# A change to a kernel

A Trainium2 kernel in Tile. Each change is traced through the code before it is run; then its result is given, and at the end why.

## The inputs

From the reference program:

~~~python
D_MODEL = 1024
BATCH = 1
SEQ = 512
DEPTH = 1
GRID_W = 64
CTX_LEN = 256
N_ADA = 9
FFN_HIDDEN = 2816
D_HYENA = 512
HYENA_N_PROJ = 3
SHORT_CONV_W = 3
FILTER_EMB_BANDS = 16
FILTER_EMB_DIM = 1 + 2 * FILTER_EMB_BANDS
FILTER_HIDDEN = 64
FILTER_INNER = 2
FILTER_OUT_SCALE = 0.02 * FILTER_HIDDEN ** -0.5
DECAY_TARGET = 1e-2
FAST_DECAY_PCT = 0.3
SLOW_DECAY_PCT = 1.5
N_DIFF_HEADS = 4
DIFF_HEAD_DIM = 64
D_DIFF = N_DIFF_HEADS * 2 * DIFF_HEAD_DIM
D_MIX = D_HYENA + D_DIFF
D_IN = HYENA_N_PROJ * D_HYENA + 3 * D_DIFF
ROPE_BASE = 10000.0
Q_BLOCK = 128
RMS_EPS = 1e-6
SUBLN_EPS = 1e-5
kernel_name = 'hybrid_hyena_diffattn_dit_layer'
_drawn_inputs = setup_inputs
def setup_inputs(seed: int = 0) -> dict:
    key = jax.random.key(seed)
    ks = jax.random.split(key, 24)
    def nrm(k, shape, s):
        return s * jax.random.normal(k, shape, jnp.float32)
    return {
        'x': nrm(ks[0], (BATCH, SEQ, D_MODEL), 1.0),
        'c': nrm(ks[1], (BATCH, D_MODEL), 1.0),
        'ctx': nrm(ks[2], (BATCH, CTX_LEN, D_MODEL), 1.0),
        'c_ctx': nrm(ks[3], (D_MODEL,), 1.0),
        'ada_w': nrm(ks[4], (DEPTH, D_MODEL, N_ADA * D_MODEL), 0.5 * D_MODEL ** -0.5),
        'ada_b': nrm(ks[5], (DEPTH, N_ADA * D_MODEL), 0.01),
        'norm_g': 1.0 + nrm(ks[6], (DEPTH, 3, D_MODEL), 0.02),
        'ffn_w_gate': nrm(ks[7], (DEPTH, 2, D_MODEL, FFN_HIDDEN), D_MODEL ** -0.5),
        'ffn_w_up': nrm(ks[8], (DEPTH, 2, D_MODEL, FFN_HIDDEN), D_MODEL ** -0.5),
        'ffn_w_down': nrm(ks[9], (DEPTH, 2, FFN_HIDDEN, D_MODEL), FFN_HIDDEN ** -0.5),
        'w_in': nrm(ks[10], (DEPTH, D_MODEL, D_IN), D_MODEL ** -0.5),
        'w_out': nrm(ks[11], (DEPTH, D_MIX, D_MODEL), D_MIX ** -0.5),
        'hyena_conv_w': nrm(ks[12], (DEPTH, SHORT_CONV_W, HYENA_N_PROJ * D_HYENA), SHORT_CONV_W ** -0.5),
        'hyena_conv_b': nrm(ks[13], (DEPTH, HYENA_N_PROJ * D_HYENA), 0.01),
        'filt_w1': nrm(ks[14], (DEPTH, FILTER_EMB_DIM, FILTER_HIDDEN), FILTER_EMB_DIM ** -0.5),
        'filt_b1': nrm(ks[15], (DEPTH, FILTER_HIDDEN), 0.1),
        'filt_w_inner': nrm(ks[16], (DEPTH, FILTER_INNER, FILTER_HIDDEN, FILTER_HIDDEN), FILTER_HIDDEN ** -0.5),
        'filt_b_inner': nrm(ks[17], (DEPTH, FILTER_INNER, FILTER_HIDDEN), 0.1),
        'filt_sin_freq': 1.0 + nrm(ks[18], (DEPTH, FILTER_HIDDEN), 0.02),
        'filt_w_out': nrm(ks[19], (DEPTH, FILTER_HIDDEN, 2 * D_HYENA), FILTER_OUT_SCALE),
        'hyena_bias': nrm(ks[20], (DEPTH, D_HYENA), 1.0),
        'diff_lambda': nrm(ks[21], (DEPTH, 4, DIFF_HEAD_DIM), 0.1),
        'diff_subln_g': 1.0 + nrm(ks[22], (DEPTH, 2 * DIFF_HEAD_DIM), 0.02),
        'final_g': 1.0 + nrm(ks[23], (D_MODEL,), 0.02),
    }
def setup_inputs(seed=0):
    import zlib
    import numpy as np
    out = dict(_drawn_inputs(seed))
    spreads = {}
    factors = {'ada_b': 3.94,
     'norm_g': 5.761,
     'hyena_conv_b': 8.0,
     'filt_w1': 2.822,
     'filt_b1': 8.0,
     'filt_b_inner': 8.0,
     'filt_sin_freq': 8.0,
     'filt_w_out': 2.951,
     'diff_subln_g': 64.0,
     'final_g': 8.087,
     'diff_lambda': 8.0}
    for name, (base, spread) in spreads.items():
        noise = np.random.default_rng([zlib.crc32(name.encode()), seed]).standard_normal(out[name].shape)
        drawn = base * np.exp(spread * noise) if base else spread * noise
        out[name] = __import__('jax').numpy.asarray(drawn.astype(out[name].dtype))
    for name, factor in factors.items():
        out[name] = (out[name] * factor).astype(out[name].dtype)
    return out
~~~

## The kernel

This version passes the check below. Parts that the changes do not touch are left out, as marked.

~~~python
import math
import numpy as np
import concourse.bass as bass
import concourse.tile as tile
from concourse import mybir
from concourse.masks import make_identity
from concourse._compat import with_exitstack
from contextlib import ExitStack
F32 = mybir.dt.float32
F32R = mybir.dt.float32r
AF = mybir.ActivationFunctionType
ALU = mybir.AluOpType
AX = mybir.AxisListType
PSUM = bass.MemoryType.PSUM
P = 128
D = 1024
KT = D // P
TL = 512
TC = 256
TT = TL + TC
# ... lines 21 to 27 stand in the diff
NL = 512
HEADS = 4
# ... lines 30 to 36 stand in the diff
SMALL, ZONE_F = 2049, 7008
START = """
x P P A P x Apv Av Av M P R0g Av Apv R0v M R0v Agpv Bg x R0v R1 Agpv B Ev M Bg B Ap R1g R1 Bv f0 R0 f0 M Av R0
Av f0 R1gv f1 R1v f0 M Bv R0v f0 Agv f1 A A M M f1 R0g R1gv B R1 Agp f1 R0v Av R1v M f0 R1v f1 f1 R0 f1 f0 f0
R1v f1
"""
SIDE = (4, 2)
SCHEDULE = """
Gv Z G G Z G Z Z Z G Z Z Z G Cg I0 Dg I0 I1 T0 T0 I1 S0 Cg Dgv T0 C S0 C Cg C X0 S0 T1 T1 S1g X0 S0 T1 Y0 Q0
Y0 Q0v S1g X1 S1g K0 X1 V0v S1 V0v Y1 V0 Y1 K0 L s00 s00 s01 Q1 w00 s01 s02 w01 Q1g V1 a00 K1 s02 a00 s03 s03
w02 w03 a00 V1 K1 s10 V1 a01 s10 Q2 s11 w10 a01 a01 s11 Q2g K2 s12 w11 s12 s13 a10 K2 a10 a10 s13 w12 w13 s20
Q3g s20 J w20 s21 Q3 K3 a11 H0 a11 s21 w21 a11 K3v s30 s30 s31 H0g s31 a20 a20 w30 H0 a20 s22 H0 s22 w31 a30
s23 a30 s23 n00g n00 w22 w23 H0 n10 a30 H0g n20g n10g n20 H0 n30 s32 s32 n30 s33 a21 n00g n20 n30g a21 n10 s33
H0g w32 W0 W0g a21 W0g W0 W0 W0 W0g W0g w33 H1g H1g H1 a31 N0 N0g H1 N0g n01gv a31 a31 N0 H1g H1g N0 n21 N0
n11 H1 H1g n31 n01 F n21g n11 n31g n31v n01 Fg n11 n21v W1g W1 W1g W1 W1 W1g W1v W1g N1g N1g N1 Fv N1g N1v N1
# ... lines 52 to 61 left out
class Arena:
    def __init__(self, ap, words, zone=0):
        self.parts, self.clock = [(0, words, ap)], 0
        self.words, self.zone = words, zone
        self.free = [(0, words - zone, 0)] + ([(words - zone, words, 0)] if zone else [])
        self.low = words
# ... lines 68 to 75 left out
    def get(self, words, at=None):
        words = (words + 7) // 8 * 8
        small = words < SMALL and self.zone > 0
        best = None
        segs = self.free
        runs = []
        for s, e, t in segs:
            if runs and runs[-1][-1][1] == s:
                runs[-1].append((s, e, t))
            else:
                runs.append([(s, e, t)])
        for run in runs:
            lo, hi = run[0][0], run[-1][1]
            if hi - lo < words:
                continue
            for start in (lo, hi - words):
                t = max(tt for s, e, tt in run if s < start + words and e > start)
                inside = start >= self.words - self.zone and self.zone > 0
                key = (small != inside, hi - lo != words, t)
                if best is None or key < best[0]:
                    best = (key, start)
        if at is not None:
            cover = sum(max(0, min(e, at + words) - max(s, at)) for s, e, _ in segs)
            best = (None, at) if cover == words else None
        if best is None:
            raise MemoryError(f"arena: no {words} words in {segs}")
        a, b = best[1], best[1] + words
        rest = []
        for s, e, t in segs:
            if e <= a or s >= b:
                rest.append((s, e, t))
                continue
            if s < a:
                rest.append((s, a, t))
            if e > b:
                rest.append((b, e, t))
        self.free = sorted(rest)
        self.low = min(self.low, sum(e - s for s, e, _ in self.free))
        return Block(self, a, b)
    def put(self, *blocks):
        for b in blocks:
            ar = b.arena
            ar.clock += 1
            ar.free = sorted(ar.free + [(b.a, b.b, ar.clock)])
# ... lines 120 to 122 left out
    def v(self, *dims):
        n = math.prod(dims)
        assert n <= self.b - self.a
        ap = self.arena.view(self.a, self.a + n)
        if len(dims) == 1:
            return ap
        names = "abcde"[:len(dims)]
        kw = {x: d for x, d in zip(names[1:], dims[1:])}
        return ap.rearrange(f"p ({' '.join(names)}) -> p {' '.join(names)}", **kw)
class Ring:
    def __init__(self, arena, n, words):
        self.blocks = [arena.get(words) for _ in range(n)]
        self.i = 0
    def next(self):
        self.i += 1
        return self.blocks[(self.i - 1) % len(self.blocks)]
@with_exitstack
def dit_layer(ctx: ExitStack, tc: tile.TileContext, a, out):
    nc = tc.nc
    V, S, G, T = nc.vector, nc.scalar, nc.gpsimd, nc.tensor
    const = ctx.enter_context(tc.tile_pool(name="const", bufs=1))
    dram = ctx.enter_context(tc.tile_pool(name="dram", bufs=1, space=bass.MemoryType.DRAM))
    ps = ctx.enter_context(tc.tile_pool(name="ps", bufs=1, space=PSUM))
    def bank2(name):
        return ps.tile([P, 1024], F32, tag="two", name=name, bufs=2)
    def bank1(name):
        return ps.tile([P, 512], F32, tag="one", name=name, bufs=4)
# ... lines 150 to 169 left out
    hg = const.tile([P, 2, 2, KT], F32, name="hg")
    A = Arena(const.tile([P, ARENA_F], F32, name="arena_f"), ARENA_F, ZONE_F)
    R = Arena(const.tile([P, ARENA_R], F32R, name="arena_r"), ARENA_R)
    sL_b, sC_b = A.get(KT * TL), A.get(KT * TC)
    sL, sC = sL_b.v(KT, TL), sC_b.v(KT, TC)
    def s_seg(seg):
        t0, n, st = seg
        return sL[:, :, t0:t0 + n] if st == 0 else sC[:, :, t0 - TL:t0 - TL + n]
    r_raw, r_h, r_l = Ring(A, 2, 2048), Ring(R, 3, 1024), Ring(R, 3, 1024)
# ... lines 179 to 185 left out
    def split(hi, lo, src, eng=V):
        S.copy(hi, src)
        eng.tensor_tensor(out=lo, in0=src, in1=hi.bitcast(F32), op=ALU.subtract)
    def stream(src, width=1024):
        raw = r_raw.next()
        nc.sync.dma_start(raw.v(2 * width), src)
        res = []
        for c in range(2):
            h, l = r_h.next().v(width), r_l.next().v(width)
            split(h, l, raw.v(2, width)[:, c, :], aux["lo"])
            res.append((h, l))
        return res
    def mm3(out_, lh, ll, rh, rl, start, stop):
        T.matmul(out_, lh, rh, start=start, stop=False)
        T.matmul(out_, lh, rl, start=False, stop=False)
        T.matmul(out_, ll, rh, start=False, stop=stop)
    def finish_mods(j, st, src):
        s0 = PC["ada_b"][0] + 8 * j
        V.tensor_tensor(out=mod[:, st, j, :], in0=src, in1=prm[:, s0:s0 + 8], op=ALU.add)
# ... lines 205 to 210 left out
    def first_mods(ring, slots, rows):
        banks = []
        def products():
            for i in range(KT):
                t = bank1(f"ada_a{i}")
                banks.append(t)
                for c in range(2):
# ... lines 218 to 220 left out
                    terms = [(cs4, h), (cs4, l)]
                    if aux["plain"]:
                        terms = [(cs0, w)]
# ... lines 224 to 230 left out
        def places():
            for i in range(KT):
# ... lines 233 to 238 left out
                V.tensor_reduce(out=red, in_=t[:, 256:264].rearrange("p (j h s) -> p j s h", j=2, h=2),
                                axis=AX.X, op=ALU.add)
# ... lines 241 to 248 left out
    def ada_sum(j, st, acc):
        red_b = A.get(KT)
        red = red_b.v(KT)
        for half in range(2):
            pt = bank1(f"ada_ps{j}_{st}{half}")
            for n in range(4):
                T.transpose(pt[:, n * P:(n + 1) * P], acc[:, (4 * half + n) * P:(4 * half + n + 1) * P], ident)
            V.tensor_reduce(out=red[:, 4 * half:4 * half + 4], in_=pt.rearrange("p (n k) -> p n k", k=P),
                            axis=AX.X, op=ALU.add)
        finish_mods(j, st, red)
        A.put(red_b)
    def ada_steps(js):
        ring = Ring(A, 2, D)
        for j in js:
            streams = (0, 1) if j < 5 else (0,)
            acc_b = [A.get(D) for _ in streams]
            for k in range(KT):
                w = ring.next().v(D)
                nc.sync.dma_start(w, a["ada"][j - 2, :, k, :])
                for st in streams:
                    acc, sc = acc_b[st].v(D), cs[:, k, st:st + 1]
                    if k == 0:
# ... lines 271 to 282 stand in the diff
        r, t = rb.v(n), tb.v(n)
        e = eps_t[:, eps_col:eps_col + 1]
        S.activation(r, mean_ps, AF.Abs_reciprocal_sqrt, bias=e)
        V.scalar_tensor_tensor(out=t, in0=mean_ps, scalar=e, in1=r, op0=ALU.add, op1=ALU.mult)
        V.scalar_tensor_tensor(out=t, in0=t, scalar=-0.5, in1=r, op0=ALU.mult, op1=ALU.mult)
        V.scalar_tensor_tensor(out=r, in0=t, scalar=1.5, in1=r, op0=ALU.add, op1=ALU.mult)
        tmp.put(tb)
        return rb
    def rms_sum(seg, n_add=KT, tmp=A, eng=V):
        s, n = s_seg(seg), seg[1]
        acc_b, sq = tmp.get(n), [tmp.get(n) for _ in range(2)]
        S.activation(acc_b.v(n), s[:, 0, :], AF.Square)
        for k in range(1, KT):
            S.activation(sq[k % 2].v(n), s[:, k, :], AF.Square)
            if k < n_add:
                eng.tensor_tensor(out=acc_b.v(n), in0=acc_b.v(n), in1=sq[k % 2].v(n), op=ALU.add)
        return [acc_b] + (sq if n_add == KT else [sq[(KT - 1) % 2], sq[KT % 2]]), n_add
    def rms_rinv(seg, name, blocks, n_add, tmp=A):
        n = seg[1]
        m = bank1(f"ms_{name}")[:, :n]
        left = KT - n_add
# ... lines 304 to 307 left out
    def modulate(seg, nidx, uh, ul, k, y, rb):
        t0, n, st = seg
        sc, sh = gsc[:, st, nidx, k:k + 1], mod[:, st, 3 * nidx, k:k + 1]
        hi, lo = uh[:, k, t0:t0 + n], ul[:, k, t0:t0 + n]
        V.scalar_tensor_tensor(out=y, in0=s_seg(seg)[:, k, :], scalar=sc, in1=rb.v(n), op0=ALU.mult, op1=ALU.mult)
        S.activation(hi, y, AF.Identity, bias=sh)
# ... lines 314 to 318 left out
    def adaln(seg, nidx, u, name):
        n = seg[1]
        sums = rms_sum(seg)
# ... lines 322 to 352 left out
        V.tensor_tensor(out=lo, in0=t[1], in1=e, op=ALU.add)
        V.tensor_tensor(out=hi, in0=e, in1=t[1], op=ALU.subtract)
# ... lines 355 to 384 left out
    def filter_spectrum():
# ... lines 386 to 395 left out
        for half in range(2):
            for lt in range(4):
# ... lines 398 to 402 left out
                for d in range(2):
                    V.tensor_tensor(out=hd[:, d, :], in0=hp[:, d, :], in1=dec, op=ALU.mult)
                if lt == 0:
                    V.memset(hd[0:1, 1, :], 0.0)
                for i, op in enumerate((ALU.add, ALU.subtract)):
                    t = t_r.next().v(HC)
                    aux["ew"].tensor_tensor(out=t, in0=hd[:, 0, :], in1=hd[:, 1, :], op=op)
                    split(s_b[i][0].v(4, HC)[:, lt, :], s_b[i][1].v(4, HC)[:, lt, :], t)
                if half and lt == 3:
                    A.put(flt["h"], flt["w"], *dec_r.blocks, *hd_r.blocks, *t_r.blocks)
                yield
            for ft in range(2):
                t = dft_fwd(fw, lambda par, trig, m: [b.v(4, HC)[:, 2 * par + m, :] for b in s_b[trig]],
                            ft, [bank1(f"dft_k{half}{ft}{i}") for i in range(2)])
                sp_b = sp_r.next()
                sp = sp_b.v(2, 2 * HC)
                combine(t, sp[:, 0, :], sp[:, 1, :])
                nc.gpsimd.dma_start(kspec_d[half, ft], sp_b.v(4, HC))
# ... lines 421 to 457 stand in the diff
                split(ah[:, fi, :], al[:, fi, :], act)
                side(f0 + fi)
            if last:
                A.put(*act_b.blocks)
            def down(i, wh, wl, d, seg):
                t0, n, st = seg
                t = bank1(f"dn{idx}{g}{i}{d}")[:, :n]
                for f in range(nf):
                    mm3(t, wh[:, f, :], wl[:, f, :], ah[:, f, t0:t0 + n], al[:, f, t0:t0 + n], f == 0, f == nf - 1)
# ... lines 467 to 473 stand in the diff
                    wgt = stream(wsrc[dp], nf * P)
                    for d2 in range(2):
                        wh, wl = [w.rearrange("p (f d) -> p f d", f=nf) for w in wgt[d2]]
                        d = 2 * dp + d2
                        for i, seg in enumerate(segs):
                            down(i, wh, wl, d, seg)
                A.put(ah_b, al_b)
            else:
                A.put(*u_b)
                wd_b = [R.get(nf * D, wd_at + i * nf * D) for i in range(2)]
                wdh, wdl = [b.v(4, 2, nf, P) for b in wd_b]
                for dp in range(4):
                    raw = r_raw.next()
                    nc.sync.dma_start(raw.v(2 * nf * P), wsrc[dp])
                    split(wdh[:, dp], wdl[:, dp], raw.v(2, nf, P))
                after = before_last()
                for i, seg in enumerate(tail_segs):
                    for d in range(KT):
                        if i and d == 0:
                            yield
                        down(i, wdh[:, d // 2, d % 2], wdl[:, d // 2, d % 2], d, seg)
                        if i == len(tail_segs) - 1 and d == KT - 1:
                            A.put(ah_b, al_b, *wd_b)
                        if i:
# ... lines 498 to 503 stand in the diff
    split(cs4[:, :, 0:2], cs4[:, :, 2:4], cs)
    S.copy(cs0[:, :, 0:2], cs)
    u_b = [R.get(KT * TT, U_AT + i * KT * TT) for i in range(2)]
    uh, ul = u_b[0].v(KT, TT), u_b[1].v(KT, TT)
    spec = filter_spectrum()
    act_b = Ring(A, 2, TT)
    with tc.tile_pool(name="early", bufs=1) as early:
        E = Arena(early.tile([P, ARENA_R2], F32, name="arena_e"), ARENA_R2)
        ada_ring, rows = Ring(E, 3, 1024), Ring(E, 1, 256)
        spare = r_raw.blocks[1]
        ada_ring.blocks += [Block(A, spare.a + i * 1024, spare.a + (i + 1) * 1024) for i in range(2)]
        y_r = [Ring(E, 2, TL), Ring(E, 2, TC)]
        slots = [(r_h.blocks[2].v(1024), r_l.blocks[2].v(1024)), [b.v(KT * TT)[:, KT * TT - 1024:] for b in u_b]]
        first = {}
# ... lines 518 to 521 left out
            nc.sync.dma_start(sC, a["ctxT"])
            yield
        def first_norm(i):
            seg = (SEG_L, SEG_C)[i]
            sums = rms_sum(seg, tmp=E, eng=aux["ew"])
            yield
            rb = rms_rinv(seg, f"a{i}", *sums, tmp=E)
            yield
            for k in range(KT):
                y = y_r[i].next().v(seg[1])
# ... lines 532 to 538 stand in the diff
            for k in range(KT):
                for m in range(2):
                    if m not in first:
                        first[m] = bank2(f"gu0{m}")
                    wh, wl = first["w"][m]
                    mm3(first[m][:, t0:t0 + n], wh[:, k, :], wl[:, k, :], uh[:, k, t0:t0 + n], ul[:, k, t0:t0 + n],
                        k == 0, k == KT - 1)
                yield
        prods, places = first_mods(ada_ring, slots, rows)
        parts = {"x": load_x(), "A": prods, "M": places, "P": filter_mlp(), "R0": first_norm(0), "R1": first_norm(1),
                 "E": first_weights(), "f0": first_tile(0), "f1": first_tile(1), "B": spec}
        for word in START.split():
            take(parts, word)
        for name, g in parts.items():
            assert name == "B" or next(g, 0) == 0, name
    R.extend(ctx.enter_context(tc.tile_pool(name="late", bufs=1)).tile([P, ARENA_R2], F32R, name="arena_r2"),
# ... lines 555 to 582 stand in the diff
            mm3(pp, h[:, k, :], l[:, k, :], uh[:, k, t0:t0 + n], ul[:, k, t0:t0 + n], k == 0, k == KT - 1)
    yhy_d = dram.tile([4, P, TL], F32, name="yhy_d")
    def hy_tile(i, wgt, dst):
        t = bank1(f"hy_ps{i}")
        proj(t, wgt[0], wgt[1], 0, TL)
        w0 = PC["conv_w"][0]
        S.activation(dst, t, AF.Identity, scale=prm[:, w0 + 12 + i:w0 + 13 + i], bias=pc("conv_b", i))
        V.scalar_tensor_tensor(out=dst[:, 1:], in0=t[:, :TL - 1], scalar=prm[:, w0 + i:w0 + i + 1],
                               in1=dst[:, 1:], op0=ALU.mult, op1=ALU.add)
        V.scalar_tensor_tensor(out=dst[:, :TL - 1], in0=t[:, 1:], scalar=prm[:, w0 + 24 + i:w0 + 25 + i],
                               in1=dst[:, :TL - 1], op0=ALU.mult, op1=ALU.add)
    dft_b = {}
    def dft_load():
        for n, at in (("e", A_AT), ("o", A_AT + 4096), ("t", A_AT + 6144)):
            dft_b[n] = [R.get(1024, at), R.get(1024, at + 1024)]
        raw = r_raw.next()
        nc.sync.dma_start(raw.v(2048), a["dft"][0])
        for i, n in enumerate("eo"):
# ... lines 601 to 607 left out
    def hy_in(half):
# ... lines 609 to 611 left out
        for c2 in range(2):
            ct = 2 * half + c2
            x_b = [A.get(TL) for _ in range(2)]
            wgt = stream(a["win"][ct])
# ... lines 616 to 643 left out
    def hy_spec(half):
# ... lines 645 to 647 left out
        for ft in range(2):
# ... lines 649 to 654 left out
            t_b = A.get(4 * HC)
# ... lines 656 to 668 left out
    def hy_x0(half):
        wgt = stream(a["win"][4 + half])
# ... lines 671 to 714 left out
        V.tensor_tensor(out=x, in0=t, in1=rope[:, 0, :], op=ALU.mult)
        V.stream_shuffle(sw, raw, mask)
        aux["ew"].tensor_tensor(out=sw, in0=sw, in1=rope[:, 1, :], op=ALU.mult)
        V.tensor_tensor(out=x, in0=x, in1=sw, op=ALU.add)
        A.put(raw_b, sw_b)
    def qk(hd):
# ... lines 721 to 723 left out
        wgt = stream(a["win"][6 + hd])
# ... lines 725 to 737 left out
    def values(c):
# ... lines 739 to 741 left out
        wgt = [[w.rearrange("p (k f) -> p k f", k=4) for w in x] for x in res]
        for t2 in range(3):
            t = bank1(f"v_ps{c}{t2}").rearrange("p (a f) -> p a f", a=2)
            for tt in range(2 * t2, 2 * t2 + 2):
                for k in range(KT):
                    wh, wl = wgt[k // 4]
# ... lines 748 to 772 left out
        V.tensor_tensor(out=lp, in0=lam_in[:, :, 0, :], in1=lam_in[:, :, 1, :], op=ALU.mult)
        V.tensor_reduce(out=l8[:, 0:2], in_=lp, axis=AX.X, op=ALU.add)
        S.activation(l8[:, 2:4], l8[:, 0:2], AF.Exp)
        late["nlam"] = l8[:, 4:5]
        V.scalar_tensor_tensor(out=late["nlam"], in0=l8[:, 3:4], scalar=-LAM_INIT, in1=l8[:, 2:3],
                               op0=ALU.add, op1=ALU.subtract)
# ... lines 779 to 782 left out
    pr, zs = {}, {}
    def scores(hd, qt):
        z = zs[hd, qt] = late["z"].next().v(8)
        pr[hd, qt] = []
        for s in range(2):
            b = stk[hd][s].v(2048)
            qs, kh, kl = b[:, qt * P:(qt + 1) * P], b[:, TL:TL + TT], b[:, TL + TT:]
# ... lines 790 to 808 left out
        V.tensor_tensor(out=z[:, 3:4], in0=z[:, 3:4], in1=late["nlam"], op=ALU.mult)
# ... lines 810 to 816 left out
    def attend(hd, half):
# ... lines 818 to 820 left out
        for g in range(3):
# ... lines 822 to 828 left out
            ah, al = b.v(2, 512)[:, 0, :], b.v(2, 512)[:, 1, :]
# ... lines 830 to 850 left out
        T.matmul(m, ones_e, sq, start=True, stop=True)
# ... lines 852 to 854 left out
        V.tensor_tensor(out=sq, in0=rb.v(256), in1=o, op=ALU.mult)
# ... lines 856 to 859 left out
    def wo_evac(t, d, seg):
        dst = s_seg(seg)[:, d, :]
        V.scalar_tensor_tensor(out=dst, in0=t, scalar=mod[:, 0, 5, d:d + 1], in1=dst, op0=ALU.mult, op1=ALU.add)
# ... lines 863 to 872 left out
    def wo(group, half):
        seg = (SEG_A, SEG_B)[half]
# ... lines 875 to 878 left out
        for rw in range(2):
            res = stream(a["wout"][group, rw])
            for c, wgt in enumerate(res):
                wh, wl = [w.rearrange("p (d k f) -> p d k f", d=2, k=4) for w in wgt]
                for d2 in range(2):
                    d = 4 * rw + 2 * c + d2
                    t = bank1(f"wo{group}{half}{d}")[:, :256]
                    for k in range(4):
                        mm3(t, wh[:, d2, k, :], wl[:, d2, k, :], yh[:, k, :], yl[:, k, :], k == 0, k == 3)
                    wo_evac(t, d, seg)
                    if d == KT - 1 and group:
                        A.put(*yat[half])
                    elif d == KT - 1:
                        late["users"] -= 1
                        if not late["users"]:
                            A.put(*late["yhy"])
                    yield
    def norm2(half):
        if not half:
            late["u"] = [R.get(KT * TL, U_AT + i * KT * TL) for i in range(2)]
        yield from adaln((SEG_A, SEG_B)[half], 2, lambda: [b.v(KT, TL) for b in late["u"]], f"c{half}")
    def first_tiles():
        late["act"] = A.get(N_FIRST * TL)
        vh, vl = [b.v(KT, TL) for b in late["u"]]
# ... lines 903 to 909 stand in the diff
                    for k in range(KT):
                        mm3(t[:, m, :], wh[:, k, :], wl[:, k, :], vh[:, k, t0:t0 + n], vl[:, k, t0:t0 + n],
                            k == 0, k == KT - 1)
                yield
                S.activation(act, t[:, 0, :], AF.Silu)
                V.tensor_tensor(out=act, in0=t[:, 1, :], in1=act, op=ALU.mult)
                yield
    def norm_c():
        for i, _ in enumerate(adaln(SEG_C, 1, lambda: (uh, ul), "b1")):
# ... lines 919 to 921 left out
    parts = {"Z": rest, "G": adaln(SEG_L, 1, lambda: (uh, ul), "b0"), "D": dft_load(), "C": norm_c(), "L": lam_prep(), "J": yhy_load(), "F": first_tiles()}
    for i in range(2):
        parts.update({f"I{i}": hy_in(i), f"T{i}": hy_fwd(i), f"S{i}": hy_spec(i), f"X{i}": hy_x0(i),
                      f"Y{i}": hy_out(i), f"V{i}": values(i), f"H{i}": wo(0, i), f"W{i}": wo(1, i), f"N{i}": norm2(i)})
    for h in range(HEADS):
        parts.update({f"Q{h}": qk(h), f"K{h}": stack_qk(h)})
        for q in range(4):
            parts.update({f"s{h}{q}": scores(h, q), f"w{h}{q}": weights(h, q)})
        for i in range(2):
            parts.update({f"a{h}{i}": attend(h, i), f"n{h}{i}": head_norm(h, i)})
    words = SCHEDULE.split()
    last_u, last_q, last_w, last_a = (max(i for i, w in enumerate(words) if w[0] in ws) for ws in ("IXQV", "Q", "w", "a"))
    for i, word in enumerate(words):
        take(parts, word)
        if i == last_u:
            A.put(*u_b)
        if i == last_q:
            A.put(late["rope"])
        if i == last_w:
            A.put(*late["p"][1].blocks, *late["z"].blocks, late["lam"])
        if i == last_a:
            A.put(*late["p"][0].blocks, *late["a"])
    for name, g in parts.items():
        if name != "F":
# ... lines 946 to 951 stand in the diff
            n = seg[1]
            s = s_seg(seg)
            sums = rms_sum(seg, KT - i)
            yb = A.get(KT * n)
            y = yb.v(KT, n)
            for k in range(KT):
                if k % 4 == 1:
                    S.activation(y[:, k, :], s[:, k, :], AF.Copy, scale=pc("fg", k))
            rb = rms_rinv(seg, f"f{i}", *sums)
            for k in range(KT):
                if k % 4 == 1:
                    G.tensor_tensor(out=y[:, k, :], in0=y[:, k, :], in1=rb.v(n), op=ALU.mult)
                else:
                    V.scalar_tensor_tensor(out=y[:, k, :], in0=s[:, k, :], scalar=pc("fg", k), in1=rb.v(n),
                                           op0=ALU.mult, op1=ALU.mult)
                if k % 4 == 3:
                    nc.sync.dma_start(out[i, k // 4], y[:, k - 3:k + 1, :])
# ... lines 969 to 975 stand in the diff
def _shape_constants():
    f32 = np.float32
    perm = np.concatenate([np.arange(0, NL, 2), np.arange(1, NL, 2)])
    t = np.linspace(0.0, 1.0, NL, dtype=f32)[:, None]
    omega = (f32(2.0 * math.pi / NL) * np.arange(NL, dtype=f32))[:, None]
    bands = np.linspace(1e-4, 15, 16, dtype=f32)[None, :]
    ang = (omega * bands).astype(f32)
    emb = np.concatenate([t, np.cos(ang.astype(np.float64)), -np.sin(ang.astype(np.float64))], axis=-1).astype(f32)
    embT = np.zeros((P, NL // 2), f32)
    embT[:33], embT[64:97] = np.split(emb[perm].T, 2, axis=1)
    deltas = np.abs(np.linspace(math.log(1e-2) / 1.5, math.log(1e-2) / 0.3, DH, dtype=f32))
    decay = np.exp((-t * deltas).astype(np.float64)).astype(f32)
    dec = decay[perm].reshape(4, P, 2, HC).transpose(2, 0, 1, 3) / f32(512.0)
    i = np.arange(256)
    mats = []
    for par in range(2):
        th = 2 * math.pi * (np.outer(2 * i + par, 2 * i + 1) % 2048) / 2048.0
        mats.append(np.stack([np.cos(th), np.sin(th)], axis=1))
# ... lines 994 to 1000 left out
    for p in range(P):
        d = p % 64
        ax, half, j = d // 32, (d % 32) // 16, d % 16
        th = ((rows if ax == 0 else cols) * inv[j]).astype(f32).astype(np.float64)
# ... lines 1005 to 1008 left out
def _layout(i):
    f = {k: np.asarray(v) for k, v in i.items()}
    prm = np.zeros((P, NPC), np.float32)
    def put(name, v):
        prm[:v.shape[0], PC[name][0]:PC[name][1]] = v
# ... lines 1014 to 1016 left out
    put("g", _cols(f["norm_g"][0].reshape(-1)))
    put("conv_w", _cols(f["hyena_conv_w"][0].reshape(-1)))
    put("conv_b", _cols(f["hyena_conv_b"][0]))
    put("hbias", _cols(f["hyena_bias"][0]))
    put("subg", _cols(f["diff_subln_g"][0]))
    put("fg", _cols(f["final_g"]))
    put("fb", np.tile(np.concatenate([f["filt_b1"][0][:, None], f["filt_b_inner"][0].T], axis=1), (2, 1)))
    put("freq", np.tile(f["filt_sin_freq"][0][:, None], (2, 1)))
    put("lam", np.broadcast_to(f["diff_lambda"][0].reshape(1, 256), (P, 256)))
    w = {}
    w["prm"] = prm
    w["xT"] = f["x"][0].T.reshape(KT, P, TL).transpose(1, 0, 2)
    w["ctxT"] = f["ctx"][0].T.reshape(KT, P, TC).transpose(1, 0, 2)
# ... lines 1030 to 1043 stand in the diff
    w["wv"] = f["w_in"][0][:, 2560:].reshape(KT, P, 2, 256).transpose(2, 1, 0, 3).reshape(2, P, 2048)
    w["wout"] = (f["w_out"][0].reshape(2, 4, P, 2, 4, P).transpose(0, 3, 2, 4, 1, 5).reshape(2, 2, P, 2048))
    fw = np.zeros((64, 3, 64), np.float32)
    fw[:33, 0], fw[:, 1:] = f["filt_w1"][0], f["filt_w_inner"][0].transpose(1, 0, 2)
    w["filt_w"] = np.zeros((P, 3, P), np.float32)
    w["filt_w"][:64, :, :64] = w["filt_w"][64:, :, 64:] = fw
    w["filt_wo"] = f["filt_w_out"][0].reshape(64, 2, 2, HC).transpose(0, 2, 1, 3).reshape(64, 2 * DH)
    w.update(_shape_constants())
    return {k: np.ascontiguousarray(v) for k, v in w.items()}
# ... lines 1053 to 1059 stand in the diff
        args[name] = nc.dram_tensor(f"in_{name}", x.shape, F32, kind="ExternalInput").ap()
    o = nc.dram_tensor("out_T", (2, 2, P, 4, 256), F32, kind="ExternalOutput").ap()
    with tile.TileContext(nc) as tc:
        dit_layer(tc, args, o)
    r = run_bass_kernel_spmd(nc, [arrays], core_ids=[0])
    y = r.results[0]["out_T"]
    return np.ascontiguousarray(y.transpose(0, 4, 1, 3, 2).reshape(1, TL, D))
~~~

## The check

Each version is built for the chip and then run in the instruction-level simulator with its race detector on. The run must end, and the outputs must be finite and agree with the reference within bounds. A version can fail by a data race, a semaphore race, a deadlock, NaN or inf, wrong values, a read of memory that it has not written, or a refusal by the build. The simulator fills memory that was never written with NaN and refuses most reads of bytes that still belong to an earlier tile. Tile gives a tile its slot at its first write; tiles of one tag take their slots in the order in which the code first writes them, while other ready work may be reordered; a deadlock over slots is found when the kernel is built.

## Change 1, to the kernel above

~~~diff
--- before.py
+++ after.py
@@ -21,7 +21,10 @@
 FF = 2816
 NFT = FF // P
 GROUPS = (5, 6, 7, 4)
-ADA = range(2, 9)
+GROUPS1 = (4, 2, 4, 4, 4, 4)
+PACE = {"p": 0.2, 2: 0.35, 4: 1.6}
+HT = TT // 2
+ADA = range(2, 8)
 N_FIRST = 2
 DH = 512
 HC = 256
@@ -30,7 +33,7 @@
 EPS = 1e-6
 SUB_EPS = 1e-5
 LAM_INIT = 0.8 - 0.6 * math.exp(0.0)
-ARENA_R, ARENA_R2, ARENA_F = 26624, 8192, 17248
+ARENA_R, ARENA_R2, ARENA_F = 28672, 8192, 18496
 GAP = 64
 R2_AT = ARENA_R + GAP
 U_AT, A_AT = 6144, 18432
@@ -271,12 +274,11 @@
                         V.tensor_scalar(out=acc, in0=w, scalar1=sc, scalar2=None, op0=ALU.mult)
                     else:
                         V.scalar_tensor_tensor(out=acc, in0=w, scalar=sc, in1=acc, op0=ALU.mult, op1=ALU.add)
-                if k % 2:
                     yield
             for st in streams:
                 ada_sum(j, st, acc_b[st].v(D))
-            A.put(*acc_b)
-            yield
+                A.put(acc_b[st])
+                yield
         A.put(*ring.blocks)
     def rinv_of(mean_ps, eps_col, n, tmp=A):
         rb, tb = tmp.get(n), tmp.get(n)
@@ -421,37 +423,30 @@
                 if half and ft:
                     A.put(*sp_r.blocks, *s_b[0], *s_b[1], *m_b[0], *m_b[1])
                 yield
-    def ffn(idx, n_tok, segs, tail_segs, u_b, uh, ul, places, wd_at, side, before_last, pre=None, first=None, act_b=None):
-        two = n_tok > 512
-        act_b = act_b or Ring(A, 2, n_tok)
+    def ffn(idx, n_tok, segs, tail_segs, u_b, uh, ul, places, wd_at, side, before_last, first):
+        act_b = Ring(A, 2, n_tok)
         f0 = 0
         for g, nf in enumerate(GROUPS):
             last = g == len(GROUPS) - 1
             ah_b, al_b = [R.get(nf * n_tok, x) for x in places(g, nf)]
             ah, al = ah_b.v(nf, n_tok), al_b.v(nf, n_tok)
             for fi in range(nf):
-                if first and f0 + fi < N_FIRST:
+                if f0 + fi < N_FIRST:
                     for _ in first:
                         pass
                     split(ah[:, fi, :], al[:, fi, :], late["act"].v(N_FIRST, n_tok)[:, fi, :])
                     if fi == N_FIRST - 1:
                         A.put(late["act"])
                     continue
-                if pre and f0 + fi == 0:
-                    pg, pu = [t[:, :n_tok] for t in pre]
-                else:
-                    wgt = stream(a["wgu"][idx, f0 + fi])
-                    if two:
-                        pg, pu = bank2(f"g{idx}{g}{fi}")[:, :n_tok], bank2(f"u{idx}{g}{fi}")[:, :n_tok]
-                    else:
-                        t = bank2(f"gu{idx}{g}{fi}")
-                        pg, pu = t[:, 0:n_tok], t[:, 512:512 + n_tok]
-                    for m, pp in enumerate((pg, pu)):
-                        wh, wl = [w.rearrange("p (k f) -> p k f", k=KT) for w in wgt[m]]
-                        for t0, n, _ in segs:
-                            for k in range(KT):
-                                mm3(pp[:, t0:t0 + n], wh[:, k, :], wl[:, k, :],
-                                    uh[:, k, t0:t0 + n], ul[:, k, t0:t0 + n], k == 0, k == KT - 1)
+                wgt = stream(a["wgu"][f0 + fi])
+                t = bank2(f"gu{idx}{g}{fi}")
+                pg, pu = t[:, 0:n_tok], t[:, 512:512 + n_tok]
+                for m, pp in enumerate((pg, pu)):
+                    wh, wl = [w.rearrange("p (k f) -> p k f", k=KT) for w in wgt[m]]
+                    for t0, n, _ in segs:
+                        for k in range(KT):
+                            mm3(pp[:, t0:t0 + n], wh[:, k, :], wl[:, k, :],
+                                uh[:, k, t0:t0 + n], ul[:, k, t0:t0 + n], k == 0, k == KT - 1)
                 act = act_b.next().v(n_tok)
                 S.activation(act, pg, AF.Silu)
                 V.tensor_tensor(out=act, in0=pu, in1=act, op=ALU.mult)
@@ -467,7 +462,7 @@
                 dst = s_seg(seg)[:, d, :]
                 V.scalar_tensor_tensor(out=dst, in0=t, scalar=hg[:, st, idx, d:d + 1], in1=dst,
                                        op0=ALU.mult, op1=ALU.add)
-            wsrc = [a["wd"][idx, (f0 * P * D + dp * nf * P * 256):(f0 * P * D + (dp + 1) * nf * P * 256)]
+            wsrc = [a["wd"][(f0 * P * D + dp * nf * P * 256):(f0 * P * D + (dp + 1) * nf * P * 256)]
                     .rearrange("(p x) -> p x", p=P) for dp in range(4)]
             if not last:
                 for dp in range(4):
@@ -498,6 +493,239 @@
                             yield
                     after(i)
             f0 += nf
+    def macaron1(u_b, uh, ul, pre, act_b, side, steps):
+        NP0 = GROUPS1[0]
+        x_b = [R.get(1024, A_AT + 12 * 2 * HT), R.get(1024, R2_AT + 6144), R.get(1024, R2_AT + 7168)]
+        slots = [(b.v(2, 512)[:, 0, :], b.v(2, 512)[:, 1, :])
+                 for b in x_b + r_h.blocks[::-1] + r_l.blocks[::-1]]
+        NS = len(slots)
+        ab = R.get(2 * 4 * TT, R2_AT)
+        acts = {}
+        def act_views(nf):
+            return [ab.v(2, 4, TT)[:, i, 0:nf, :] for i in range(2)]
+        acts[0] = act_views(NP0)
+        ah, al = acts[0]
+        for f in range(NP0):
+            if f == 0:
+                pg, pu = [t[:, :TT] for t in pre]
+            else:
+                wgt = stream(a["wgu0"][f])
+                pg, pu = bank2(f"g0{f}")[:, :TT], bank2(f"u0{f}")[:, :TT]
+                for m, pp in enumerate((pg, pu)):
+                    wh, wl = [w.rearrange("p (k f) -> p k f", k=KT) for w in wgt[m]]
+                    for t0, n, _ in (SEG_L, SEG_C):
+                        for k in range(KT):
+                            mm3(pp[:, t0:t0 + n], wh[:, k, :], wl[:, k, :],
+                                uh[:, k, t0:t0 + n], ul[:, k, t0:t0 + n], k == 0, k == KT - 1)
+            act = act_b.next().v(TT)
+            S.activation(act, pg, AF.Silu)
+            V.tensor_tensor(out=act, in0=pu, in1=act, op=ALU.mult)
+            split(ah[:, f, :], al[:, f, :], act)
+            side(f)
+        t_b = [[R.get(4 * HT, A_AT + (2 * i + j) * 4 * HT) for j in range(2)] for i in range(3)]
+        def blk(kh, th):
+            return [w[:, 4 * kh:4 * kh + 4, HT * th:HT * th + HT] for w in (uh, ul)]
+        b11, b12, b21, b22 = blk(0, 0), blk(0, 1), blk(1, 0), blk(1, 1)
+        t1, t2, t3 = [[b.v(4, HT) for b in x] for x in t_b]
+        t4 = b12
+        def token_sums():
+            z_ = A.get(2 * HT)
+            x, y, z = [b.v(2, HT) for b in act_b.blocks + [z_]]
+            def sub(eng, o, p, q, op=ALU.subtract):
+                p, q = [w.bitcast(F32) if w.dtype == F32R else w for w in (p, q)]
+                eng.tensor_tensor(out=o, in0=p, in1=q, op=op)
+            for q in range(2):
+                c = slice(2 * q, 2 * q + 2)
+                p11, p12, p21, p22 = [[w[:, c, :] for w in b] for b in (b11, b12, b21, b22)]
+                sub(G, z, p12[1], p11[1])
+                sub(V, x, p12[0], p11[0])
+                sub(G, y, p22[0], p12[0])
+                sub(V, x, x, z, ALU.add)
+                split(t1[0][:, c, :], t1[1][:, c, :], x)
+                yield
+                sub(G, z, p22[1], p12[1])
+                sub(V, x, p22[0], x)
+                sub(V, x, x, p22[1], ALU.add)
+                split(t2[0][:, c, :], t2[1][:, c, :], x)
+                yield
+                sub(V, y, y, z, ALU.add)
+                split(t3[0][:, c, :], t3[1][:, c, :], y)
+                if q:
+                    A.put(z_)
+                yield
+                sub(V, x, p21[0], x)
+                sub(V, x, x, p21[1], ALU.add)
+                split(t4[0][:, c, :], t4[1][:, c, :], x)
+                yield
+        units, order = [], []
+        f0, done = 0, 0
+        for g, nf in enumerate(GROUPS1):
+            last = g == len(GROUPS1) - 1
+            if g:
+                for pr in range(nf // 2):
+                    for m in range(2):
+                        units.append(a["wgu1"][(f0 - NP0) // 2 + pr, m])
+                        order += [("p", (g, pr, m, j), len(units) - 1) for j in range(7)]
+            n_d = min(KT, 2048 // (nf * P))
+            for d in range(KT):
+                if d % n_d == 0:
+                    at = f0 * P * D + d * nf * P * P
+                    units.append(a["wd1"][at:at + n_d * nf * P * P].rearrange("(p x) -> p x", p=P))
+                order.append(("d", (g, nf, d, d % n_d), len(units) - 1))
+            f0 += nf
+        raws = {}
+        def load(u):
+            if u < len(units):
+                raws[u] = r_raw.next()
+                nc.sync.dma_start(raws[u].v(2048)[:, :units[u].shape[1]], units[u])
+        s_r = [A.get(512) for _ in range(2)]
+        sv = [b.v(512) for b in s_r]
+        def source(i):
+            kind, arg, u = order[i]
+            if kind == "d":
+                g, nf, d, dd = arg
+                return raws[u].v(2048)[:, dd * nf * P:(dd + 1) * nf * P], []
+            a11, a12, a21, a22 = [raws[u].v(4, 512)[:, k, :] for k in range(4)]
+            j = arg[3]
+            src = (a11, sv[1], a21, sv[0], a12, a22, sv[1])[j]
+            sums = {1: [(sv[0], a21, a22, ALU.add), (sv[1], sv[0], a11, ALU.subtract)],
+                    2: [(a21, a11, a21, ALU.subtract)], 6: [(sv[1], a12, sv[1], ALU.subtract)]}.get(j, [])
+            return src, sums
+        def sums_of(i):
+            if i < len(order):
+                for o, p, q, op in source(i)[1]:
+                    V.tensor_tensor(out=o, in0=p, in1=q, op=op)
+        def cast(i):
+            u = order[i][2]
+            if i == 0 or order[i - 1][2] != u:
+                load(u + 1)
+            src = source(i)[0]
+            S.copy(slots[i % NS][0][:, :src.shape[1]], src)
+        def low(i):
+            src = source(i)[0]
+            h, l = [w[:, :src.shape[1]] for w in slots[i % NS]]
+            V.tensor_tensor(out=l, in0=src, in1=h.bitcast(F32), op=ALU.subtract)
+        st = {}
+        def product(g, pr, m, j, slot):
+            if j == 0:
+                st["ab"], st["cd"] = bank2(f"ab{g}{pr}{m}"), bank2(f"cd{g}{pr}{m}")
+            at = (0, 1, 2, 3, 0, 2, 3)[j]
+            o = st["cd" if at > 1 else "ab"][:, 512 * (at % 2):512 * (at % 2) + HT]
+            bh, bl = (b11, t2, t3, t1, b21, t4, b22)[j]
+            wh, wl = [w.rearrange("p (k f) -> p k f", k=4) for w in slot]
+            for k in range(4):
+                terms = ((wh, bh), (wh, bl), (wl, bh))
+                for n, (w, b) in enumerate(terms):
+                    T.matmul(o, w[:, k, :], b[:, k, :], start=j < 4 and k + n == 0, stop=k == 3 and n == 2,
+                             skip_group_check=True)
+        def after_product(g, pr, m, j, banks):
+            pa, pb, pc_, pd = [banks[i // 2][:, 512 * (i % 2):512 * (i % 2) + HT] for i in range(4)]
+            act = [b.v(2, HT) for b in act_b.blocks]
+            ah, al = acts[g]
+            def out(i, t, src=None):
+                o = act[i][:, t, :]
+                if m == 0:
+                    S.activation(o, o if src is None else src, AF.Silu)
+                else:
+                    V.tensor_tensor(out=o, in0=src, in1=o, op=ALU.mult)
+            def add(i, t, p, q):
+                if m == 0:
+                    V.tensor_tensor(out=act[i][:, t, :], in0=p, in1=q, op=ALU.add)
+                    out(i, t)
+                else:
+                    w = st["w_r"].next().v(HT)
+                    V.tensor_tensor(out=w, in0=p, in1=q, op=ALU.add)
+                    out(i, t, w)
+            if "u_r" not in st:
+                st["u_r"], st["w_r"] = Ring(A, 2, HT), Ring(A, 2, HT)
+            u_r, w_r = st["u_r"], st["w_r"]
+            if j == 0:
+                st["u"] = u_r.next().v(HT)
+                S.copy(st["u"], pa)
+            elif j == 1:
+                V.tensor_tensor(out=st["u"], in0=pb, in1=st["u"], op=ALU.add)
+            elif j == 2:
+                st["w"] = act[1][:, 1, :] if m == 0 else w_r.next().v(HT)
+                V.tensor_tensor(out=st["w"], in0=pc_, in1=st["u"], op=ALU.add)
+            elif j == 3:
+                V.tensor_tensor(out=st["w"], in0=pd, in1=st["w"], op=ALU.add)
+                out(1, 1, st["w"])
+            elif j == 4:
+                out(0, 0, pa)
+            elif j == 5:
+                add(1, 0, pc_, st["u"])
+                if m:
+                    split(ah[:, 2 * pr + 1, :], al[:, 2 * pr + 1, :], act_b.blocks[1].v(TT))
+            else:
+                add(0, 1, pd, st["u"])
+                if m:
+                    split(ah[:, 2 * pr, :], al[:, 2 * pr, :], act_b.blocks[0].v(TT))
+        def down(g, nf, d, slot, seg):
+            t0, n, strm = seg
+            t = bank1(f"dn0{g}{d}{strm}")[:, :n]
+            ah, al = acts[g]
+            wh, wl = [w[:, :nf * P].rearrange("p (f d) -> p f d", f=nf) for w in slot]
+            fs = [f for i in range(nf // 2) for f in (2 * i + 1, 2 * i)] if g else range(nf)
+            for f in fs:
+                mm3(t, wh[:, f, :], wl[:, f, :], ah[:, f, t0:t0 + n], al[:, f, t0:t0 + n], f == fs[0], f == fs[-1])
+            return t
+        def after_down(t, d, seg):
+            dst = s_seg(seg)[:, d, :]
+            V.scalar_tensor_tensor(out=dst, in0=t, scalar=hg[:, seg[2], 0, d:d + 1], in1=dst, op0=ALU.mult, op1=ALU.add)
+        LA = NS - 1
+        load(0)
+        for i in range(LA):
+            sums_of(i)
+            cast(i)
+            low(i)
+        sums, paced = token_sums(), [0.0]
+        pending, n = None, len(order)
+        def pace(share):
+            paced[0] += share
+            while paced[0] >= 1:
+                paced[0] -= 1
+                next(steps, None)
+        for i, (kind, arg, u) in enumerate(order):
+            last = kind == "d" and arg[0] == len(GROUPS1) - 1
+            slot = slots[i % NS]
+            if kind == "p":
+                if arg[3] == 0:
+                    acts[arg[0]] = act_views(GROUPS1[arg[0]])
+                product(*arg, slot)
+                post = lambda arg=arg, banks=(st["ab"], st["cd"]): after_product(*arg, banks)
+            else:
+                g, nf, d, _ = arg
+                if pending and d == 0:
+                    pending()
+                    pending = None
+                ts = [(down(g, nf, d, slot, seg), d, seg) for seg in ((SEG_L,) if last else (SEG_L, SEG_C))]
+                post = lambda ts=ts: [after_down(*x) for x in ts]
+            ahead = i + LA
+            if ahead < n:
+                cast(ahead)
+                sums_of(ahead + 1)
+            if pending:
+                pending()
+            if ahead < n:
+                low(ahead)
+            pending = post
+            if kind == "d" and arg[0] == 0:
+                next(sums, None)
+            elif not last:
+                pace(PACE["p" if kind == "p" else arg[1]])
+        pending()
+        for _ in steps:
+            raise ValueError("modulations left")
+        assert next(sums, 0) == 0
+        A.put(*st["u_r"].blocks, *st["w_r"].blocks, *s_r, *act_b.blocks)
+        R.put(*u_b, *[b for x in t_b for b in x])
+        yield
+        for i in range(n - KT, n):
+            g, nf, d, _ = order[i][1]
+            after_down(down(g, nf, d, slots[i % NS], SEG_C), d, SEG_C)
+            if d == KT - 1:
+                R.put(ab, *x_b)
+            yield
     SEG_L, SEG_C = (0, TL, 0), (TL, TC, 1)
     SEG_A, SEG_B = (0, TL // 2, 0), (TL // 2, TL // 2, 0)
     S.activation(cs.rearrange("p k s -> p s k"), pc("c", 0, 16).rearrange("p (s k) -> p s k", s=2), AF.Silu)
@@ -532,7 +760,7 @@
                 modulate(seg, 0, uh, ul, k, y, rb)
                 yield
         def first_weights():
-            first["w"] = [[w.rearrange("p (k f) -> p k f", k=KT) for w in x] for x in stream(a["wgu"][0, 0])]
+            first["w"] = [[w.rearrange("p (k f) -> p k f", k=KT) for w in x] for x in stream(a["wgu0"][0])]
             yield
         def first_tile(i):
             t0, n, _ = (SEG_L, SEG_C)[i]
@@ -555,28 +783,16 @@
              R2_AT, ARENA_R2)
     steps = ada_steps(ADA)
     def side(f):
-        if f < len(SIDE):
-            for _ in range(SIDE[f]):
-                next(spec)
+        for _ in range(SIDE[f] if f < len(SIDE) else 0):
+            next(spec)
         if f == len(SIDE) - 1:
             assert next(spec, 0) == 0
-        elif f >= len(SIDE):
-            next(steps, None)
-            next(steps, None)
-    u1 = {}
-    def before0():
-        for _ in steps:
-            pass
-        u1["b"] = [R.get(KT * TT, U_AT + i * KT * TT) for i in range(2)]
-        u1["h"], u1["l"] = [b.v(KT, TT) for b in u1["b"]]
-        return lambda i: None
-    def places0(g, nf):
-        first, last = g == 0, g == len(GROUPS) - 1
-        return (R2_AT if first else A_AT), (R2_AT if first else A_AT) + nf * TT if first or last else R2_AT
-    rest = ffn(0, TT, [SEG_L, SEG_C], [SEG_L, SEG_C], u_b, uh, ul, places0, R2_AT, side, before0,
-               pre=[first[m] for m in range(2)], act_b=act_b)
+        for _ in range((2, 6, 6, 4)[f]):
+            next(steps)
+    rest = macaron1(u_b, uh, ul, [first[m] for m in range(2)], act_b, side, steps)
     next(rest)
-    u_b, uh, ul = u1["b"], u1["h"], u1["l"]
+    u_b = [R.get(KT * TT, U_AT + i * KT * TT) for i in range(2)]
+    uh, ul = u_b[0].v(KT, TT), u_b[1].v(KT, TT)
     def proj(pp, h, l, t0, n):
         h, l = [w.rearrange("p (k f) -> p k f", k=KT) for w in (h, l)]
         for k in range(KT):
@@ -903,7 +1119,7 @@
         for t0, n, _ in (SEG_A, SEG_B):
             for f in range(N_FIRST):
                 act = late["act"].v(N_FIRST, TL)[:, f, t0:t0 + n]
-                wgt = stream(a["wgu"][1, f])
+                wgt = stream(a["wgu"][f])
                 t = bank1(f"gu1_{f}{t0}").rearrange("p (m t) -> p m t", m=2)
                 for m in range(2):
                     wh, wl = [w.rearrange("p (k f) -> p k f", k=KT) for w in wgt[m]]
@@ -946,6 +1162,7 @@
             assert next(g, 0) == 0, name
     u_b = late["u"]
     uh, ul = u_b[0].v(KT, TL), u_b[1].v(KT, TL)
+    steps = ada_steps(range(8, 9))
     def before1():
         def after(i):
             seg = (SEG_A, SEG_B)[i]
@@ -969,7 +1186,7 @@
             A.put(rb, yb)
         return after
     for _ in ffn(1, TL, [SEG_L], [SEG_A, SEG_B], u_b, uh, ul,
-        lambda g, nf: (A_AT, A_AT + nf * TL), R2_AT, lambda f: None, before1, first=parts["F"]):
+                 lambda g, nf: (A_AT, A_AT + nf * TL), R2_AT, lambda f: [next(steps, None) for _ in range(4)], before1, parts["F"]):
         pass
 def _cols(v):
     return np.ascontiguousarray(np.asarray(v, np.float32).reshape(-1, P).T)
@@ -1030,14 +1247,18 @@
     w["ada"] = f["ada_w"][0].reshape(KT, P, 9, D)[:, :, 2:].transpose(2, 1, 0, 3)
     w["ada01"] = f["ada_w"][0].reshape(2, 4, P, 9, KT, P)[:, :, :, :2].transpose(4, 0, 2, 1, 3, 5).reshape(2 * KT, P, 1024)
     gu = np.stack([f["ffn_w_gate"][0], f["ffn_w_up"][0]], axis=1)
-    w["wgu"] = gu.reshape(2, 2, KT, P, NFT, P).transpose(0, 4, 3, 1, 2, 5).reshape(2, NFT, P, 2048)
-    wd = f["ffn_w_down"][0]
-    parts, f0 = [], 0
-    for nf in GROUPS:
-        x = wd[:, f0 * P:(f0 + nf) * P].reshape(2, nf, P, 4, 2, P).transpose(0, 3, 2, 4, 1, 5)
-        parts.append(x.reshape(2, -1))
-        f0 += nf
-    w["wd"] = np.concatenate(parts, axis=1)
+    plain = gu.reshape(2, 2, KT, P, NFT, P).transpose(0, 4, 3, 1, 2, 5).reshape(2, NFT, P, 2048)
+    w["wgu0"], w["wgu"] = plain[0, :GROUPS1[0]], plain[1]
+    w["wgu1"] = (gu[0].reshape(2, KT, P, NFT, P)[:, :, :, GROUPS1[0]:].reshape(2, KT, P, -1, 2, P)
+                 .transpose(3, 0, 2, 4, 1, 5).reshape(-1, 2, P, 2048))
+    for name, wd, groups in (("wd1", f["ffn_w_down"][0, 0], GROUPS1), ("wd", f["ffn_w_down"][0, 1], GROUPS)):
+        parts, f0 = [], 0
+        for nf in groups:
+            n_d = 2 if name == "wd" else min(KT, 2048 // (nf * P))
+            x = wd[f0 * P:(f0 + nf) * P].reshape(nf, P, KT // n_d, n_d, P).transpose(2, 1, 3, 0, 4)
+            parts.append(x.reshape(-1))
+            f0 += nf
+        w[name] = np.concatenate(parts)
     win = f["w_in"][0][:, :2560].reshape(KT, P, 20, P).transpose(2, 1, 0, 3)
     order = [(4 + i, 8 + i) for i in range(4)] + [(0, 1), (2, 3)] + [(12 + i, 16 + i) for i in range(4)]
     w["win"] = np.stack([np.concatenate([win[i].reshape(P, 1024), win[j].reshape(P, 1024)], axis=1) for i, j in order])
@@ -1053,7 +1274,7 @@
 def kernel(**inputs):
     import concourse.bacc as bacc
     from concourse.bass_utils import run_bass_kernel_spmd
-    nc = bacc.Bacc("TRN2", target_bir_lowering=False, num_devices=1)
+    nc = bacc.Bacc("TRN2", target_bir_lowering=False, num_devices=1, dynamic_dma_scratch_size=2048)
     arrays, args = {}, {}
     for name, x in _layout(inputs).items():
         arrays[f"in_{name}"] = x
~~~

### Trace

1. Hunks in order.
 - Constants: `GROUPS1`, `PACE`, `HT`=384, `ADA`=2..7; `ARENA_R` 28672, `ARENA_F` 18496.
 - `ada_steps`: a yield per k and per stream, and one `A.put` and yield per stream.
 - `ffn` serves only the second FFN; `wgu` and `wd` lose an index.
 - New `macaron1`: R blocks at A_AT and R2_AT, nine weight slots, `r_raw`, PSUM tags "two" and "one", arena A temporaries.
 - `first_weights` reads `wgu0`.
 - `side` drives `spec` and `steps`; `rest` becomes `macaron1`.
 - `first_tiles` indexes `a["wgu"][f]`.
 - `ada_steps(range(8, 9))` runs inside the last FFN.
 - Host layouts `wgu0`, `wgu1`, `wd1`, `wd`.
 - `dynamic_dma_scratch_size=2048`.

2. SBUF space. Old arenas: (26624+8192+17248)·4 = 208256 B. New: (28672+8192+18496)·4 = 221440 B, which is 13184 more. The Trainium skill gives 224 KiB active per partition with 16 KiB of DMA scratch. If the argument is in bytes per partition, scratch falls by 14336 B, so slack grows by 1152 B. The visible SWDGE user is `nc.gpsimd.dma_start(kspec_d[half, ft], sp_b.v(4, HC))`: 4 KiB per partition, one contiguous run each, so 9 descriptors per engine per side, or 144 B. That is small beside 2 KiB on 16 partitions per ring. Closes on that reading of the argument.

3. Arena R. The rings take 0..6144 and `u_b` 6144..18432 = A_AT. `t_b` is six blocks of 1536: 18432..27648. `x_b[0]` is at 18432+9216 = 27648, ending at 28672 = ARENA_R. `ab` takes R2_AT..+6144 and the other `x_b` blocks end at +8192. All disjoint. Is 27648 free while `spec` is alive? `get` tries the low start first and prefers the oldest time; the spectrum used to fit below 26624. Its R lines are left out, so this stays slightly open. `t_b` is taken after the four `side` calls, when `spec` is exhausted.

4. Arena A. Fixed: 4096+2048+4096 = 10240, leaving 8256. At `side(0)`: act 1536, ada ring 2048, acc 2048, plus probably two spectrum blocks of 1024: 7680. In the main loop, while `z_` is live: 1536+2048+1024 (`s_r`)+768 (`z_`) = 5376; `z_` goes at the seventh `next(sums)`, then `u_r`/`w_r` add 1536 and the acc blocks of j=3 2048: 8192, plus 8 for `red` = 8200. Could `u_r` split a freed acc hole? Side takes 2+6+6+4 = 18 steps, all of them j=2, so no acc block is live when `u_r` is made in the second product iteration. Free then is 3648, for four blocks of 384 and then the two acc blocks of j=3. The sum closes; exact hole shapes depend on left-out lines.

5. Step counts. j=2,3,4 give 18 yields each and j=5,6,7 give 9: 81. After 18, 63 remain plus one to finish. Pacing: products 14+4·28 = 126 at 0.2 is 25.2; eight d at 0.35 is 2.8; 24 at 1.6 is 38.4; total 66.4. The `raise ValueError` is not reached. j=2 is finished in `side`, before `hg[..., 0, ...]` is read.

6. Algebra. `wgu1` is (pair, m, P, fi, KT, f), so the 512-column quarters are a11, a12, a21, a22. S1=a21+a22, S2=S1−a11, S3=a11−a21, S4=a12−S2. Token sums give T1=b12−b11, T2=b22−T1, T3=b22−b12, and x=b21−T2, the negative of the usual T4. Products: j0 a11·b11→pa, j1 S2·T2→pb, j2 S3·T3→pc, j3 S1·T1→pd, j4 a12·b21 added to pa, j5 a22·t4 to pc, j6 S4·b22 to pd. U2=pa+pb; c22=U2+pc+pd before the additions; c21=U2+pc and c12=U2+pd after them. The identities hold. `t4 = b12` overwrites only a quarter that no product reads.

7. PSUM. Each of pa..pd starts at a multiple of 512 words, its own bank. `start=j < 4 and k + n == 0` clears only that bank's bits; j4..j6 add where bits are set, and the Trainium skill allows a synchronised mid-group read. Is each partial read before it is changed? `pending()` trails by one: pa is copied in iteration j=1 and changed at j=4; pc read in j=3, changed at j=5; pd read in j=4, changed at j=6. Tile adds the dependencies.

8. Slots of "two". The next `ab` is first written at j=0; the old `ab` was last read by `after_product` j=4, emitted in iteration j=5. The next `cd` is written at j=2, after the old j=6 post came out in iteration j=0. No cycle. For "one": two tiles per d, the previous pair still live, four slots; its reads are emitted in the same iteration. An `ada_ps` tile adds one to two live.

9. Weight slots. NS=9, LA=8. At i, `cast(ahead)` writes slot (i−1)%9, whose matmuls are already emitted. Entries 0..7 are the group-0 d entries; `sums_of(8)` is never called, but order[8] is j=0, with no sums. In the loop `sums_of(ahead + 1)` precedes `low(ahead)`: before low j=0 (a11) it writes sv; before low j=1 (sv[1]) it writes a21; before low j=5 (a22) it writes sv[1]. No source is clobbered.

10. `r_raw`. `load(u + 1)` happens at the first cast of u and replaces u−1, whose last `low` was emitted an iteration earlier. A d unit with nf=2 is 8·2·128 = 2048 columns; nf=4 gives n_d=4, also 2048. `at = f0*P*D + d*nf*P*P` matches the host's block order.

11. Activations and down. At d=0 the last post is flushed before `down` reads `ab`. The next group's splits follow all of the previous group's down matmuls. `token_sums` yields eight times for eight group-0 d entries, so t1..t4 exist before j=0 of group 1. GpSimd touches only SBUF there.

12. Z. The first yield comes after `SEG_L` is complete. Eight Z words precede I0, the first stream after it; the last eight slots out of nine still hold their weights, partly in `r_h`/`r_l`. Does G overwrite them? `adaln` writes the new `u_b` and A temporaries. `ab` is released only at d=7, and C follows all Z.

13. Second FFN. Positional arguments match, `first` last. f=0,1 skip `side`; f=2,3,4 give 12 calls for nine yields and the end, so j=8 is done before the first `down` reads `hg[..., 1, ...]`. Lines 205 to 210, which presumably fill `hg`, are left out. The new `wd` packing with n_d=2 reproduces the old order.

14. Weighing: no printed line gives a race, a missing writer or a wrong index. The riskiest access is the j≥4 accumulation into banks already read, closed by the delayed `pending()` with one group per bank. What remains is placement in A and R, where a failure would be a `MemoryError` at build, and then the reduced scratch. A pass is forecast.

Verdict before the run: it passes the check (chance of passing: 83 in 100).

### Result

The version passed the check. It also gave the right result on a Trainium2 chip.

## Why change 1 passed

A near version read memory that it had not written, or went out of bounds:

~~~text
RuntimeError: Attempt to read data for psum tensor cd101_1550 (id: 61) accessed memory that's potentially conflicting with
  - cd100_1437 (line 149, id: 59)
~~~

From that version to this one (the hunks that bear on the fault; 9 others are left out):

~~~diff
--- before.py
+++ after.py
@@ -618,7 +619,6 @@
                     T.matmul(o, w[:, k, :], b[:, k, :], start=j < 4 and k + n == 0, stop=k == 3 and n == 2,
                              skip_group_check=True)
-        def after_product(g, pr, m, j):
-            pa, pb = [st["ab"][:, 512 * i:512 * i + HT] for i in range(2)]
-            pc_, pd = [st["cd"][:, 512 * i:512 * i + HT] for i in range(2)]
+        def after_product(g, pr, m, j, banks):
+            pa, pb, pc_, pd = [banks[i // 2][:, 512 * (i % 2):512 * (i % 2) + HT] for i in range(4)]
             act = [b.v(2, HT) for b in act_b.blocks]
             ah, al = acts[g]
@@ -688,7 +693,10 @@
                     acts[arg[0]] = act_views(GROUPS1[arg[0]])
                 product(*arg, slot)
-                post = lambda arg=arg: after_product(*arg)
+                post = lambda arg=arg, banks=(st["ab"], st["cd"]): after_product(*arg, banks)
             else:
                 g, nf, d, _ = arg
+                if pending and d == 0:
+                    pending()
+                    pending = None
                 ts = [(down(g, nf, d, slot, seg), d, seg) for seg in ((SEG_L,) if last else (SEG_L, SEG_C))]
                 post = lambda ts=ts: [after_down(*x) for x in ts]
~~~

The easiest place to break is the seam between two seven-product runs. In the iteration with `j == 0`, `product` rebinds `st["ab"], st["cd"]` to new tiles before `pending()` emits the previous run's `j == 6` post, whose `add(0, 1, pd, st["u"])` must read the old `cd`. What keeps it right is `post = lambda arg=arg, banks=(st["ab"], st["cd"]): after_product(*arg, banks)`: the default argument fixes the tiles when the lambda is made.

The near version's `after_product(g, pr, m, j)` looked up `st["cd"]` when called. At g=1, pr=0 the `m=0, j=6` post therefore took `pd` from `cd101`, which is first written only at `j == 2` of that run. The message fits: a read of `cd101` over memory that still belongs to `cd100`, which is two tiles earlier in tag "two" (`ab101` comes between) and so, with `bufs=2`, held the slot before it. It names both tiles but not the instruction; the `j == 6` read follows from the code, because Python evaluates `st["cd"]` in the body of `after_product` when the function is called. The checker's rule is that most reads of bytes that still belong to an earlier tile are refused.

With the tuple, the old `cd` is read before `cd101` is first written, and the accumulated partials come from the right banks.

The trace in hindsight. The deciding step is 8: its "old j=6 post came out in iteration j=0" places the risky read exactly, but it takes for granted that the post still names the old tiles and never quotes the `banks` default argument. Step 14 credits the delayed `pending()` for the j≥4 accumulation; at the seam that same delay creates the hazard of the message, and the tuple closes it. Recounting agrees: 81 yields, 18 taken in `side`, shares summing to 66.4, arenas of 221440 B, eight Z words before `I0`. Steps 3, 4 and 13 rested partly on left-out lines, and step 2 on reading the scratch argument as bytes per partition. The pass settles that the blocks and scratch fit and that no modulation step is left over.

To carry over. When post-processing is deferred by one iteration past a point that rebinds a shared name to a new PSUM tile, check that the deferred function captured the old tile when it was created, not when it is called.
